# A change to a kernel

A Trainium2 kernel in Tile for eight cores. Each change is traced through the code before it is run; then its result is given, and at the end why.

## The inputs

From the reference program:

~~~python
D_MODEL = 1024
BATCH = 1
SEQ = 512
DEPTH = 1
DEC_BATCH = 1
DEC_SEQ = 1024
PAST_LEN = 128
HEAD_DIM = 64
N_Q_A = 8
N_KV_A = 2
GROUP_A = N_Q_A // N_KV_A
N_HEADS_B = 8
WIDTH_A = N_Q_A * HEAD_DIM
WIDTH_B = N_HEADS_B * HEAD_DIM
MIX_WIDTH = WIDTH_A + WIDTH_B
KV_WIDTH_A = N_KV_A * HEAD_DIM
IN_PROJ_WIDTH = WIDTH_A + 2 * KV_WIDTH_A + 3 * WIDTH_B
Q_BLOCK = 128
GRID_W = 64
ROPE_AXIS_DIM = HEAD_DIM // 2
ROPE_THETA = 10000.0
NA_KH = 8
NA_KW = 16
D_FF = 2816
CONV_W = 3
PLE_DIM = 256
EPS = 1e-6
kernel_name = "hymba_gqa_natten_convffn_ple_encoder"
_drawn_inputs = setup_float32
def setup_float32(seed: int = 0) -> dict:
    key = jax.random.key(0)
    ks = jax.random.split(key, 24)
    f32 = jnp.float32
    def nrm(k, shape, scale):
        return jax.random.normal(k, shape, f32) * scale
    def gain(k, shape):
        return 1.0 + 0.05 * jax.random.normal(k, shape, f32)
    return {
        "x_prompt": nrm(ks[0], (BATCH, SEQ, D_MODEL), 1.0),
        "x_sample": nrm(ks[1], (DEC_BATCH, DEC_SEQ, D_MODEL), 1.0),
        "p_prompt": nrm(ks[2], (DEPTH, BATCH, SEQ, PLE_DIM), 1.0),
        "p_sample": nrm(ks[3], (DEPTH, DEC_BATCH, DEC_SEQ, PLE_DIM), 1.0),
        "attn_norm": gain(ks[4], (DEPTH, D_MODEL)),
        "w_in": nrm(ks[5], (DEPTH, D_MODEL, IN_PROJ_WIDTH), D_MODEL ** -0.5),
        "q_norm_a": gain(ks[6], (DEPTH, HEAD_DIM)),
        "k_norm_a": gain(ks[7], (DEPTH, HEAD_DIM)),
        "rpb_b": nrm(ks[8], (DEPTH, N_HEADS_B, 2 * NA_KH - 1, 2 * NA_KW - 1), 0.1),
        "out_norm_a": gain(ks[9], (DEPTH, WIDTH_A)),
        "out_norm_b": gain(ks[10], (DEPTH, WIDTH_B)),
        "w_out": nrm(ks[11], (DEPTH, MIX_WIDTH, D_MODEL), MIX_WIDTH ** -0.5),
        "ffn_norm": gain(ks[12], (DEPTH, D_MODEL)),
        "w_up": nrm(ks[13], (DEPTH, D_MODEL, 2 * D_FF), D_MODEL ** -0.5),
        "conv_w": nrm(ks[14], (DEPTH, CONV_W, 2 * D_FF), CONV_W ** -0.5),
        "conv_b": nrm(ks[15], (DEPTH, 2 * D_FF), 0.02),
        "w_down": nrm(ks[16], (DEPTH, D_FF, D_MODEL), D_FF ** -0.5),
        "ple_norm": gain(ks[17], (DEPTH, D_MODEL)),
        "w_ple_gate": nrm(ks[18], (DEPTH, D_MODEL, D_MODEL), D_MODEL ** -0.5),
        "w_ple": nrm(ks[19], (DEPTH, PLE_DIM, D_MODEL), PLE_DIM ** -0.5),
        "final_norm": gain(ks[20], (D_MODEL,)),
    }
def setup_float32(seed=0):
    import zlib
    import numpy as np
    out = dict(_drawn_inputs(seed))
    spreads = {}
    factors = {'conv_b': 4.965, 'ple_norm': 21.724}
    for name, (base, spread) in spreads.items():
        noise = np.random.default_rng([zlib.crc32(name.encode()), seed]).standard_normal(out[name].shape)
        drawn = base * np.exp(spread * noise) if base else spread * noise
        out[name] = __import__('jax').numpy.asarray(drawn.astype(out[name].dtype))
    for name, factor in factors.items():
        out[name] = (out[name] * factor).astype(out[name].dtype)
    return out
def setup_inputs():
    return {k: jnp.asarray(v).astype(jnp.bfloat16) for k, v in setup_float32(0).items()}
~~~

## The kernel

This version passes the check below. Parts that the changes do not touch are left out, as marked.

~~~python
import ml_dtypes
import numpy as np
import concourse.bass as bass
from concourse import mybir
AX8 = ("core_a", "core_b", "hbm")
BF = mybir.dt.bfloat16
F32 = mybir.dt.float32
ALU = mybir.AluOpType
ACT = mybir.ActivationFunctionType
AXL = mybir.AxisListType
NEG = -1.0e30
EPS = 1e-6
GROUPS = [list(range(8))]
LIMIT = 50.0
ENGS = (mybir.EngineType.PE, mybir.EngineType.Activation, mybir.EngineType.DVE)
D = 1024
KC = 8
DFF = 2816
NI = 22
NTOT = 196
def input_shard_spec():
    return {
        "rpb_b": (None, AX8, None, None),
        "p_prompt": (None, None, AX8, None),
        "p_sample": (None, None, AX8, None),
    }
def _rope_consts():
    t = np.arange(1024)
    row, col = (t // 64).astype(np.float32), (t % 64).astype(np.float32)
    fr = (10000.0 ** (-np.arange(0, 32, 2, dtype=np.float32) / 32)).astype(np.float32)
    ar, ac = row[:, None] * fr[None], col[:, None] * fr[None]
    cos = np.concatenate([np.cos(ar), np.cos(ar), np.cos(ac), np.cos(ac)], -1)
    sin = np.concatenate([-np.sin(ar), np.sin(ar), -np.sin(ac), np.sin(ac)], -1)
    pack = lambda a: a.reshape(8, 128, 64).transpose(1, 0, 2)
    return np.stack([pack(cos), pack(sin)], 1)
def _mask_consts():
    p = np.arange(128)
    c = 63 - (p % 64)
    ri = p // 64
    kc = np.arange(64)
    cs = np.clip(c - 8, 0, 48)
    ok = (kc[None] >= cs[:, None]) & (kc[None] < cs[:, None] + 16)
    cm = np.where(ok, 0.0, NEG)
    s = np.arange(-4, 6)
    dr = s[None] - ri[:, None]
    rm = np.where((dr >= -4) & (dr <= 3), 0.0, NEG)
    return cm, rm
def kernel(tc, ins, outs):
    nc = tc.nc
    pidv = nc.vector.partition_id()
    pids = nc.sync.partition_id()
    bf = lambda a: np.ascontiguousarray(a).astype(ml_dtypes.bfloat16)
    ident_d = nc.inline_tensor(bf(np.eye(128)), name="c_ident")
    rev = np.zeros((128, 128))
    for r in range(2):
        for c in range(64):
            rev[r * 64 + 63 - c, r * 64 + c] = 1.0
    blk = np.zeros((128, 128))
    blk[:64, :64] = 1.0
    blk[64:, 64:] = 1.0
    rope_d = nc.inline_tensor(bf(_rope_consts().reshape(128, 2 * 8 * 64)), name="c_rope")
    cm, rm = _mask_consts()
    cst_d = nc.inline_tensor(bf(np.concatenate([rev, blk, cm, rm], 1)), name="c_misc")
    pad_d = nc.dram_tensor("rpb_pad", [16, 128], BF)
    seqs = [
        dict(nm="s", ntok=1024, NT=8, blk=128, n=130, x=ins["x_sample"], p=ins["p_sample"], out=outs[1]),
        dict(nm="p", ntok=512, NT=4, blk=64, n=66, x=ins["x_prompt"], p=ins["p_prompt"], out=outs[0]),
    ]
    w_in, w_out, w_up, w_down = ins["w_in"], ins["w_out"], ins["w_up"], ins["w_down"]
    with (
        tc.sbuf_pool(name="perm", bufs=1) as perm,
    ):
        psum_cm = tc.psum_pool(name="psum", bufs=1)
        psum = psum_cm.__enter__()
        def ps_tile(shape, dt=F32):
            return psum.tile(shape, dt, tag="ps", bufs=2, name="ps")
        def st_tile(shape, dt=F32):
            return psum.tile(shape, dt, tag="st", bufs=3, name="st")
        ident = perm.tile([128, 128], BF, name="ident")
        ones = perm.tile([128, 128], BF, name="ones")
        cst = perm.tile([128, 330], BF, name="cst")
        vecs = perm.tile([128, 3, 128], BF, name="vecs")
        vt = perm.tile([128, 3, 128], F32, name="vt")
        nc.vector.memset(ones[:], 1.0)
        epst = perm.tile([128, 1], F32, name="epst")
        nc.vector.memset(epst[:], EPS)
        def dve_rsqrt(out, ms, denom, tag):
            pr_, n_ = out.shape[0], out.shape[1]
            x = perm.tile([128, n_], F32, tag=tag + "x", bufs=1, name="rsx")[0:pr_]
            t = perm.tile([128, n_], F32, tag=tag + "t", bufs=1, name="rst")[0:pr_]
            nc.vector.tensor_scalar(x, ms, 1.0 / denom, EPS, ALU.mult, ALU.add)
            oi, xi = out.bitcast(mybir.dt.int32), x.bitcast(mybir.dt.int32)
            nc.vector.tensor_scalar(oi, xi, 1, None, ALU.arith_shift_right)
            nc.vector.tensor_scalar(oi, oi, -1.0, float(0x5F3759DF), ALU.mult, ALU.add)
            for _ in range(2):
                nc.vector.scalar_tensor_tensor(t, out, -0.5, out, ALU.mult, ALU.mult)
                nc.vector.tensor_tensor(t, t, x, ALU.mult)
                nc.vector.scalar_tensor_tensor(out, t, 1.5, out, ALU.add, ALU.mult)
        nc.scalar.preload_act_table_set("natural_log_exp_and_others")
        def act_rsqrt(out, in_, denom):
            nc.scalar.activation(out, in_, ACT.Ln, scale=1.0 / denom, bias=epst[:])
            nc.scalar.activation(out, out, ACT.Exp, scale=-0.5)
        wout = perm.tile([128, 8, D], BF, tag="wout", name="wout")
        wup_g = [(g * 4, min(4, NI - g * 4)) for g in range(6)]
        wup = [perm.tile([128, KC, 2, cnt * 128], BF, name=f"wup{g}") for g, (i0, cnt) in enumerate(wup_g[:1])]
        def load_wup(g):
            i0, cnt = wup_g[g]
            for hh in range(2):
                c0 = hh * DFF + i0 * 128
                nc.sync.dma_start(out=wup[g][:, :, hh, :], in_=w_up[0, :, c0 : c0 + cnt * 128].rearrange("(k p) c -> p k c", p=128))
        for q in seqs:
            q["pT"] = perm.tile([128, 2, q["blk"]], BF, name="pT" + q["nm"])
        XO = perm.tile([128, KC, NTOT], BF, name="XO")
        RECV = perm.tile([128, 8, NTOT], BF, name="RECV")
        H = perm.tile([128, KC, NTOT], F32, name="H")
        N2 = perm.tile([128, KC, NTOT], BF, name="N2")
        AC = perm.tile([128, NI, NTOT - 2], BF, name="AC")
        seqs[0]["lo"], seqs[1]["lo"] = 0, 130
        def col(k):
            return vt[:, k // 128, k % 128 : k % 128 + 1]
        CW = lambda tap, ch: (tap * 44 + ch) if tap < 2 else (128 + ch)
        CB = lambda ch: 128 + 44 + ch
        GA, GF, GP, GL, GO = 256, 264, 272, 280, 288
        phB_cm = tc.sbuf_pool(name="phB", bufs=1, side="left")
        phB = phB_cm.__enter__()
        phA_cm = tc.sbuf_pool(name="phA", bufs=1, side="right")
        phA = phA_cm.__enter__()
        if True:
            nc.sync.dma_start(out=ident[:], in_=ident_d[:, :])
            win = phA.tile([128, KC, 6, 64], BF, name="win")
            wsrc = w_in[0].rearrange("(k p) c -> p k c", p=128)
            kv = pids // 4
            offs = [pids * 64, 768 + pids * 64, 512 + kv * 64, 1280 + pids * 64, 640 + kv * 64, 1792 + pids * 64]
            for q in seqs:
                q["xn"] = phA.tile([128, q["NT"], D], BF, name="xn" + q["nm"])
            def load_x(q, t, cnt):
                src = q["x"][0, t * 128 : (t + cnt) * 128, :].rearrange("(t p) d -> p t d", p=128)
                nc.sync.dma_start(out=q["xn"][:, t : t + cnt, :], in_=src)
            def load_vec(nm, r0):
                src = ins[nm]
                src = src[0] if len(src.shape) == 2 else src
                nc.scalar.dma_start(out=vecs[r0 : r0 + 8, 2, :], in_=src.rearrange("(r c) -> r c", c=128))
            load_x(seqs[0], 0, 1)
            load_vec("attn_norm", GA - 256)
            for b in range(6):
                nc.sync.dma_start(out=win[:, :, b, :], in_=wsrc[:, :, bass.ds(offs[b], 64)])
            load_x(seqs[0], 1, 1)
            load_x(seqs[0], 2, 2)
            gq = phA.tile([128, 2, 64], BF, name="gq")
            nc.scalar.dma_start(out=gq[:, 0, :], in_=ins["q_norm_a"][0].partition_broadcast(128))
            nc.scalar.dma_start(out=gq[:, 1, :], in_=ins["k_norm_a"][0].partition_broadcast(128))
            rope = phB.tile([128, 4, 512], BF, tag="PBp", bufs=1, name="PBf")[:].rearrange("p a b -> p (a b)")[:, 0:1024].rearrange("p (a b c) -> p a b c", a=2, b=8)
            nc.scalar.dma_start(out=rope.rearrange("p a b c -> p (a b c)"), in_=rope_d[:, :])
            nc.sync.dma_start(out=cst[:], in_=cst_d[:, :])
            load_x(seqs[0], 4, 2)
            load_x(seqs[0], 6, 2)
            load_x(seqs[1], 0, 2)
            load_x(seqs[1], 2, 2)
            for vn, v0 in (("ffn_norm", GF), ("ple_norm", GP), ("final_norm", GL)):
                src = ins[vn]
                src = src[0] if len(src.shape) == 2 else src
                nc.sync.dma_start(out=vecs[v0 - 256 : v0 - 248, 1 + 1, :], in_=src.rearrange("(r c) -> r c", c=128))
            for b, nm in enumerate(("out_norm_a", "out_norm_b")):
                nc.sync.dma_start(out=vecs[32:40, 2, b * 64 : b * 64 + 64], in_=ins[nm][0].rearrange("(r c) -> r c", c=64))
            revm, blkm = cst[:, 0:128], cst[:, 128:256]
            rp = phB.tile([16, 128], BF, name="rp")
# ... lines 167 to 169 left out
            U = phB.tile([128, 14, 64], BF, name="U")
            U2 = phB.tile([128, 10, 64], BF, name="U2")
# ... lines 172 to 176 left out
            for tap in range(3):
                src = ins["conv_w"][0, tap].rearrange("(r c) -> r c", c=128)
                sl = (tap * 44, 0) if tap < 2 else (0, 1)
                nc.sync.dma_start(out=vecs[sl[0] : sl[0] + 44, sl[1], :], in_=src)
            nc.sync.dma_start(out=vecs[44:88, 1, :], in_=ins["conv_b"][0].rearrange("(r c) -> r c", c=128))
            def vec_T(j, rows):
                pt = ps_tile([128, 128], BF)
                nc.tensor.transpose(pt[:, 0:rows], vecs[0:rows, j, :], ident[0:rows, 0:rows])
                nc.vector.tensor_copy(vt[:, j, 0:rows], pt[:, 0:rows])
            ptg = ps_tile([128, 128], BF)
            nc.tensor.transpose(ptg[:, 0:8], vecs[0:8, 2, :], ident[0:8, 0:8])
            vga = phA.tile([128, 8], F32, name="vga")
            nc.vector.tensor_copy(vga[:], ptg[:, 0:8])
            for k in range(KC):
                nc.vector.tensor_scalar(win[:, k], win[:, k], vga[:, k : k + 1], None, ALU.mult)
            nc.vector.tensor_scalar(win[:, :, 1, :], win[:, :, 1, :], 0.125, None, ALU.mult)
            nc.vector.tensor_scalar(gq[:, 0, :], gq[:, 0, :], 0.125, None, ALU.mult)
            gsw = phA.tile([128, 2, 64], BF, name="gsw")
            gv = gq[:].rearrange("p a (b h f) -> p (a b) h f", b=2, h=2)
# ... lines 196 to 198 left out
            CG = phA.tile([128, 8, 2, 64], BF, name="CG")
            SG = phA.tile([128, 8, 2, 64], BF, name="SG")
            for a in range(2):
                nc.vector.tensor_tensor(CG[:, :, a, :], rope[:, 0], gq[:, a : a + 1, :].to_broadcast([128, 8, 64]), ALU.mult)
                nc.vector.tensor_tensor(SG[:, :, a, :], rope[:, 1], gsw[:, a : a + 1, :].to_broadcast([128, 8, 64]), ALU.mult)
            nb_of = {}
            def proj_tiles(q):
                NT, ntok, nm = q["NT"], q["ntok"], q["nm"]
                q["xT"] = phA.tile([128, KC, ntok + 2], BF, name="xT" + nm)
                nc.gpsimd.memset(q["xT"][:, :, 0:1], 0.0)
                nc.gpsimd.memset(q["xT"][:, :, ntok + 1 : ntok + 2], 0.0)
                q["qk"] = phA.tile([128, NT, 2, 2, 64], BF, name="qk" + nm)
                q["V"] = phB.tile([128, NT, 2, 65], BF, name="V" + nm)
                nc.gpsimd.memset(q["V"][:, :, :, 64:65], 1.0)
                q["QK"] = phB.tile([128, 3, ntok], BF, name="QK" + nm)
                nc.gpsimd.memset(q["QK"][64:128, 1, :], 0.0)
                nc.gpsimd.memset(q["QK"][0:64, 2, :], 0.0)
                nb_of[nm] = phB.tile([128, NT, 2], F32, name="nb" + nm)
                q["ssx"] = phA.tile([128, NT], F32, name="ssx" + nm)
                q["rx"] = phA.tile([128, NT], F32, name="rx" + nm)
            junk = phB.tile([128, 8, 768], BF, tag="PBs", bufs=1, name="scr")[:].rearrange("p a b -> p (a b)")[:, 0:D]
            def trans(q, t, on_act):
                xt, xT, ssx, rx = q["xn"][:, t, :], q["xT"], q["ssx"], q["rx"]
                pt = psum.tile([128, KC, 128], BF, tag="st", bufs=3, name="pt")
                for k in range(KC):
                    nc.tensor.transpose(pt[:, k, :], xt[:, k * 128 : (k + 1) * 128], ident[:])
                dst = xT[:, :, 1 + t * 128 : 1 + (t + 1) * 128]
                if on_act:
                    nc.scalar.copy(dst, pt[:])
                else:
                    nc.vector.tensor_copy(dst, pt[:])
                nc.scalar.activation(junk, xt, ACT.Square, accum_out=ssx[:, t : t + 1])
                act_rsqrt(rx[:, t : t + 1], ssx[:, t : t + 1], D)
            def project(q, t):
                xT, rx = q["xT"], q["rx"]
                pp = ps_tile([128, 6, 64])
                for k in range(KC):
                    nc.tensor.matmul(pp[:], lhsT=xT[:, k, 1 + t * 128 : 1 + (t + 1) * 128], rhs=win[:, k], start=k == 0, stop=k == KC - 1)
                nc.vector.tensor_scalar(q["qk"][:, t], pp[:, 0:4, :], rx[:, t : t + 1], None, ALU.mult)
                nc.scalar.activation(q["V"][:, t, :, 0:64], pp[:, 4:6, :], ACT.Copy, scale=rx[:, t : t + 1])
            late = []
            def rope_group(q, g0):
                qk, QK, nb = q["qk"], q["QK"], nb_of[q["nm"]]
                t = g0 + 3
                raw = qk[:, g0 : t + 1, :, 0, :].rearrange("p t a d -> p (t a) d")
                cgv = CG[:, g0 : t + 1].rearrange("p t a d -> p (t a) d")
                sq = phA.tile([128, 8, 64], BF, tag="rsq", bufs=1, name="sq")
                sqb = phA.tile([128, 8, 64], BF, tag="rsqb", bufs=3, name="sqb")
                t1 = phA.tile([128, 8, 64], BF, tag="rt1", bufs=1, name="t1")
                t2 = phA.tile([128, 8, 64], BF, tag="rt2", bufs=1, name="t2")
                rs = phA.tile([128, 8], F32, tag="rrs", bufs=2, name="rs")
                nc.vector.tensor_tensor(sq[:], raw, raw, ALU.mult)
                nc.vector.tensor_reduce(rs[:], sq[:], AXL.X, ALU.add)
                rb = qk[:, g0 : t + 1, :, 1, :].rearrange("p t a d -> p (t a) d")
                nc.gpsimd.tensor_tensor(sqb[:], rb, rb, ALU.mult)
                late.append((nb[:, g0 : t + 1, :].rearrange("p t a -> p (t a)"), sqb[:]))
                act_rsqrt(rs[:], rs[:], 64)
                nc.vector.tensor_tensor(t1[:], raw, cgv, ALU.mult)
                for a in range(2):
                    rv = qk[:, g0 : t + 1, a, 0, :].rearrange("p t (b h f) -> p t b h f", b=2, h=2)
                    gv_ = SG[:, g0 : t + 1, a, :].rearrange("p t (b h f) -> p t b h f", b=2, h=2)
                    ov = t2[:].rearrange("p (t a) (b h f) -> p t a b h f", a=2, b=2, h=2)[:, :, a]
                    for hh in range(2):
                        nc.vector.tensor_tensor(ov[:, :, :, hh, :], rv[:, :, :, 1 - hh, :], gv_[:, :, :, hh, :], ALU.mult)
                nc.vector.tensor_tensor(t1[:], t1[:], t2[:], ALU.add)
                nc.vector.tensor_tensor(raw, t1[:], rs[:].unsqueeze(2).to_broadcast([128, 8, 64]), ALU.mult)
                pq = ps_tile([128, 2, 512], BF)
                for a in range(2):
                    for j in range(4):
                        nc.tensor.transpose(pq[:, a, j * 128 : (j + 1) * 128], qk[:, g0 + j, a].rearrange("p a d -> p (a d)"), ident[:])
                cs = slice(g0 * 128, (t + 1) * 128)
                nc.vector.tensor_copy(QK[0:64, 1, cs], pq[0:64, 1, :])
                nc.vector.tensor_copy(QK[:, 0, cs], pq[:, 0, :])
                nc.vector.tensor_copy(QK[64:128, 2, cs], pq[64:128, 1, :])
            def project_all():
                tiles = [(q, t) for q in seqs for t in range(q["NT"])]
                for q in seqs:
                    proj_tiles(q)
                late.clear()
                for u in range(2):
                    trans(*tiles[u], False)
                for u, (q, t) in enumerate(tiles):
                    if u + 2 < len(tiles):
                        trans(*tiles[u + 2], u % 3 == 2)
                    project(q, t)
                    if u in (4, 8):
                        rope_group(seqs[0], u - 4)
                    if u == 11:
                        rope_group(seqs[1], 0)
                for nb_, sq_ in late:
                    nc.vector.tensor_reduce(nb_, sq_, AXL.X, ALU.add)
            def flag_of():
                m4 = phB.tile([128, 4], F32, name="m4")
                mb = phB.tile([128, 4], BF, name="mb")
                mp = phB.tile([128, 2], F32, name="mp")
                nc.vector.memset(m4[:], 0.0)
                nc.vector.tensor_reduce(m4[:, 0:2], nb_of["s"][:].rearrange("p t a -> p a t"), AXL.X, ALU.max)
                nc.vector.tensor_reduce(mp[:], nb_of["p"][:].rearrange("p t a -> p a t"), AXL.X, ALU.max)
                nc.vector.tensor_tensor(m4[:, 0:2], m4[:, 0:2], mp[:], ALU.max)
                nc.vector.tensor_reduce(m4[0:15, 2:3], rp[0:15, 48:79], AXL.X, ALU.max, apply_absolute_value=True)
                nc.vector.tensor_copy(mb[:], m4[:])
                pm = ps_tile([1, 3, 128], BF)
                for a in range(3):
                    nc.tensor.transpose(pm[:, a, :], mb[:, a : a + 1], ident[:])
                fl = phB.tile([1, 8], F32, name="fl")
                fi = phB.tile([1, 1], mybir.dt.int32, name="fi")
                nc.vector.tensor_reduce(fl[:, 0:3], pm[:], AXL.X, ALU.max)
                nc.vector.scalar_tensor_tensor(fl[:, 3:4], fl[:, 0:1], 64.0, fl[:, 1:2], ALU.mult, ALU.add)
                nc.vector.tensor_scalar(fl[:, 3:4], fl[:, 3:4], LIMIT * 16.0, None, ALU.is_le)
                nc.vector.tensor_scalar(fl[:, 4:5], fl[:, 2:3], 20.0, None, ALU.is_le)
                nc.vector.tensor_tensor(fl[:, 5:6], fl[:, 3:4], fl[:, 4:5], ALU.mult)
                nc.vector.tensor_tensor(fi[:], fl[:, 5:6], safeA[0:1, 2:3], ALU.mult)
                return nc.values_load(fi[0:1, 0:1], engines=ENGS, min_val=0, max_val=1)
            safeA = phB.tile([128, 4], F32, name="safeA")
# ... lines 313 to 315 left out
            TA = phB.tile([128, 6, 128], BF, name="TA")
            TB = phB.tile([128, 6, 128], BF, name="TB")
            def bias_tables():
                for T, ds_ in ((TA, [3, 2, 1, 0, -1, None]), (TB, [None, 1, 0, -1, -2, -3])):
                    st = st_tile([128, 8, 128])
                    for b, d in enumerate(ds_):
                        if d is None:
                            blk_ = U2[:, 0:2, :] if T is TA else U2[:, 8:10, :]
                        else:
                            blk_ = U[:, 2 * d + 6 : 2 * d + 8, :]
                        nc.tensor.matmul(st[:, b, :], lhsT=blk_.rearrange("p a c -> p (a c)"), rhs=revm, start=True, stop=True)
                    nc.scalar.activation(T[:], st[:, 0:6, :], ACT.Exp)
            SEND = phB.tile([128, 8, NTOT], BF, name="SEND")
            for q in seqs:
                q["oc"] = phB.tile([128, q["NT"], 2, 64], BF, name="oc" + q["nm"])
# ... lines 331 to 343 left out
            def attn_fast(q):
                NT, ntok, nm = q["NT"], q["ntok"], q["nm"]
                QK, V, oc = q["QK"], q["V"], q["oc"]
                PA = [phB.tile([128, NT, 512], BF, tag="PA" + nm, bufs=NT // 4, name="PA") for c in range(NT // 4)]
                PB = phB.tile([128, NT, 768 if NT == 8 else 512], BF, tag="PB" + nm, bufs=1, name="PBf")
                rng = []
                for j in range(NT):
# ... lines 351 to 354 left out
                    else:
                        rng.append((j - 2, 8, TB[:, 0 : 10 - j]))
                def a_pair(c, j):
                    st = st_tile([128, 2, 512])
                    for u in range(2):
                        nc.tensor.matmul(st[:, u, :], lhsT=QK[:, 1, (j + u) * 128 : (j + u + 1) * 128], rhs=QK[:, 0, c * 512 : (c + 1) * 512], start=True, stop=True)
                    nc.scalar.activation(PA[c][:, j : j + 2, :], st[:], ACT.Exp)
                def b_keys(j):
                    i0, i1, tab = rng[j]
                    w = (i1 - i0) * 128
                    st = st_tile([128, 1024])
                    for c0 in range(0, w, 512):
                        c1 = min(c0 + 512, w)
                        nc.tensor.matmul(st[:, c0:c1], lhsT=QK[:, 2, j * 128 : (j + 1) * 128], rhs=QK[:, 0, i0 * 128 + c0 : i0 * 128 + c1], start=True, stop=True)
                    nc.scalar.activation(PB[:, j, 0:w], st[:, 0:w], ACT.Exp)
                    nc.vector.tensor_tensor(PB[:, j, 0:w], PB[:, j, 0:w], tab.rearrange("p a c -> p (a c)"), ALU.mult)
                def norm_out(acc, i0, a):
                    rc = phB.tile([128, 4], F32, tag="rcA", bufs=3, name="rcA")
                    nc.vector.reciprocal(rc[:], acc[:, :, 64])
                    nc.vector.tensor_tensor(oc[:, i0 : i0 + 4, a, :], acc[:, :, 0:64], rc[:].unsqueeze(2).to_broadcast([128, 4, 64]), ALU.mult)
                def pv_a(c):
                    acc = ps_tile([128, 4, 65])
                    for i in range(4):
                        for j in range(NT):
                            nc.tensor.matmul(acc[:, i, :], lhsT=PA[c][:, j, i * 128 : (i + 1) * 128], rhs=V[:, j, 0, :], start=j == 0, stop=j == NT - 1)
                    norm_out(acc, 4 * c, 0)
                def pv_b(c):
                    acc = ps_tile([128, 4, 65])
                    for i in range(4 * c, 4 * c + 4):
                        js = [j for j in range(NT) if rng[j][0] <= i < rng[j][1]]
                        for j in js:
                            o = (i - rng[j][0]) * 128
                            nc.tensor.matmul(acc[:, i - 4 * c, :], lhsT=PB[:, j, o : o + 128], rhs=V[:, j, 1, :], start=j == js[0], stop=j == js[-1])
                    norm_out(acc, 4 * c, 1)
                if NT == 8:
                    for j in range(4):
                        a_pair(0, 2 * j)
                        b_keys(j)
                    for j in range(4, 8):
                        b_keys(j)
                        a_pair(1, 2 * j - 8)
                else:
                    for j in range(4):
                        b_keys(j)
                        if j % 2 == 0:
                            a_pair(0, j)
                def values():
                    for c in range(NT // 4):
                        pv_a(c)
                        pv_b(c)
                return values
            def attn_safe(q):
                NT, ntok, nm = q["NT"], q["ntok"], q["nm"]
                QK, V, oc = q["QK"], q["V"], q["oc"]
                scr = phB.tile([128, NT, 768], BF, tag="PBs", bufs=1, name="scr") if NT == 8 else phB.tile([128, 8, 768], BF, tag="PBs", bufs=1, name="scr")
                scr = scr[:].rearrange("p a b -> p (a b)")
                Q2, K2 = scr[0:65, 0:ntok], scr[0:65, 1024 : 1024 + ntok]
                NM = scr[:, 2048 : 2048 + NT * 128].rearrange("p (t d) -> p t d", d=128)
# ... lines 413 to 418 left out
                nmB = phB.tile([128, NT], F32, tag="nmB", bufs=1, name="nmB")
                smB = phB.tile([128, NT], F32, tag="smB", bufs=1, name="smB")
                def s_a(i):
                    st = st_tile([128, ntok])
                    for c0 in range(0, ntok, 512):
                        nc.tensor.matmul(st[:, c0 : c0 + 512], lhsT=QK[0:64, 0, i * 128 : (i + 1) * 128], rhs=QK[0:64, 1, c0 : c0 + 512], start=True, stop=True)
                    nc.vector.tensor_reduce(NM[:, i, 64:65], st[:], AXL.X, ALU.max, negate=True)
                def b_tile(i):
# ... lines 427 to 441 left out
                    P = PBb[i % 2]
# ... lines 443 to 446 left out
                    PT = PTb[i % 2]
# ... lines 448 to 454 left out
                    rc = phB.tile([128, 1], F32, tag="rcB", bufs=3, name="rcB")
                    nc.vector.reciprocal(rc[:], smB[:, i : i + 1])
                    nc.scalar.activation(oc[:, i, 1, :], acc[:], ACT.Copy, scale=rc[:])
                for c in range(NT // 4):
# ... lines 459 to 466 left out
                    PA = phB.tile([128, NT, 512], BF, tag="PA" + nm, bufs=NT // 4, name="PA")
# ... lines 468 to 478 left out
                    rc = phB.tile([128, 4], F32, tag="rcA", bufs=3, name="rcA")
                    nc.vector.reciprocal(rc[:], acc[:, :, 64])
                    nc.vector.tensor_tensor(oc[:, 4 * c : 4 * c + 4, 0, :], acc[:, :, 0:64], rc[:].unsqueeze(2).to_broadcast([128, 4, 64]), ALU.mult)
            project_all()
            bias_tables()
            safe = flag_of()
            for hh in range(2):
                nc.sync.dma_start(out=wout[hh * 64 : hh * 64 + 64], in_=w_out[0, hh * 512 : hh * 512 + 512, :].rearrange("(r p) c -> p r c", p=64))
            load_wup(0)
            pr = perm.tile([128, 4, 256], BF, tag="yt", name="pr")
            for z, q in enumerate(seqs):
                nc.sync.dma_start(out=pr[0 : q["blk"], z], in_=q["p"][0, 0])
            for q in seqs:
                nc.vector.tensor_copy(XO[:, :, q["lo"] : q["lo"] + q["n"]], q["xT"][:, :, bass.ds(pidv * q["blk"], q["n"])])
            phA_cm.__exit__(None, None, None)
            phR_cm = tc.sbuf_pool(name="phR", bufs=1, side="right", reuse_waits="tile")
            phR = phR_cm.__enter__()
            for g in range(1, 5):
                wup.append(phR.tile([128, KC, 2, wup_g[g][1] * 128], BF, name=f"wup{g}"))
                load_wup(g)
            wple = phR.tile([128, 2, D], BF, name="wple")
            nc.sync.dma_start(out=wple[:], in_=ins["w_ple"][0].rearrange("(k p) c -> p k c", p=128))
            values = [attn_fast(q) for q in seqs]
            for q, fn in zip(seqs, values):
                fn()
                to_send(q)
            vec_T(2, 40)
            for k in range(KC):
                nc.vector.tensor_scalar(wout[:, k, :], wout[:, k, :], col(GO + k), None, ALU.mult)
            with tc.If(safe < 1, preferred_fallthrough_block=True):
                for q in seqs:
                    attn_safe(q)
                    to_send(q)
            with tc.collective(replica_groups=GROUPS, shared_outs=[RECV[:]], sems=1) as cc:
                (sem,) = cc.sems
                inc = cc.remote_dma_broadcast_einops(RECV[:], SEND[:], remote_sem=sem, rearrange="R p S n -> S p R n")
                cc.wait_inc(sem, inc, acquire=[RECV[:]])
            phB_cm.__exit__(None, None, None)
            phL_cm = tc.sbuf_pool(name="phL", bufs=1, side="left", reuse_waits="tile")
# ... lines 518 to 521 left out
            def ps_tile(shape, dt=F32):
                return psum2.tile(shape, dt, tag="pb", bufs=4, name="pb")
            def pp_tile(shape, dt=F32):
                return psum2.tile(shape, dt, tag="pp", bufs=4, name="pp")
            def vec_T(j, rows):
                pt = pp_tile([128, 128], BF)
                nc.tensor.transpose(pt[:, 0:rows], vecs[0:rows, j, :], ident[0:rows, 0:rows])
                nc.vector.tensor_copy(vt[:, j, 0:rows], pt[:, 0:rows])
            vec_T(0, 88)
            vec_T(1, 88)
            for z, q in enumerate(seqs):
                pt = pp_tile([128, 2, 128], BF)
                for k in range(2):
                    nc.tensor.transpose(pt[:, k, 0 : q["blk"]], pr[0 : q["blk"], z, k * 128 : (k + 1) * 128], ident[0 : q["blk"], 0 : q["blk"]])
                nc.vector.tensor_copy(q["pT"][:, :, 0 : q["blk"]], pt[:, :, 0 : q["blk"]])
            wup.append(phL.tile([128, KC, 2, wup_g[5][1] * 128], BF, name="wup5"))
            nc.vector.tensor_copy(wup[5][:, 0, :, 0], RECV[:, 0, 0:2])
            load_wup(5)
            wdn = [phL.tile([128, cnt, D], BF, name=f"wdn{g}") for g, (i0, cnt) in enumerate(wup_g)]
            for g, (i0, cnt) in enumerate(wup_g):
                nc.sync.dma_start(out=wdn[g][:], in_=w_down[0, i0 * 128 : (i0 + cnt) * 128, :].rearrange("(i p) c -> p i c", p=128))
            PL = [phL.tile([128, KC, q["blk"]], BF, name="PL" + q["nm"]) for q in seqs]
            for m in range(KC):
                ps = ps_tile([128, 2, 128])
                for z, q in enumerate(seqs):
                    for k in range(2):
                        nc.tensor.matmul(ps[:, z, 0 : q["blk"]], lhsT=wple[:, k, m * 128 : (m + 1) * 128], rhs=q["pT"][:, k, :], start=k == 0, stop=k == 1)
                    if z:
                        nc.scalar.copy(PL[z][:, m, :], ps[:, z, 0 : q["blk"]])
                    else:
                        nc.vector.tensor_copy(PL[z][:, m, :], ps[:, z, 0 : q["blk"]])
# ... lines 553 to 555 left out
            def ones_sum(pn, sq, m, lag=2):
                if m >= lag:
                    nc.tensor.matmul(pn, lhsT=ones[:], rhs=sq[:, m - lag, :], start=m == lag, stop=False)
                if m == KC - 1:
                    for k in range(KC - lag, KC):
                        nc.tensor.matmul(pn, lhsT=ones[:], rhs=sq[:, k, :], start=False, stop=k == KC - 1)
            def stage_out():
# ... lines 563 to 568 left out
                r = perm.tile([128, n], F32, tag="nr", bufs=2, name="nr")
# ... lines 570 to 584 left out
                r = perm.tile([128, n], F32, tag="nr", bufs=2, name="nr")
# ... lines 586 to 591 left out
            def ffn(i, lo, n):
# ... lines 593 to 598 left out
                for hh in range(2):
                    ch = hh * NI + i
                    tt = perm.tile([128, 194], BF, tag=f"cv{hh}", bufs=3, name="cv")[:, 0 : n - 2]
# ... lines 602 to 607 left out
                gg = perm.tile([128, 194], BF, tag="gg", bufs=3, name="gg")[:, 0 : n - 2]
                nc.scalar.activation(gg, res[1], ACT.Gelu_apprx_tanh)
                nc.gpsimd.tensor_tensor(AC[:, i, lo : lo + n - 2], res[0], gg, ALU.mult)
            def stage_end(q):
# ... lines 612 to 617 left out
                def square(m):
                    if nm == "s":
                        nc.gpsimd.tensor_tensor(sq[:, m, :], h2[:, m, :], h2[:, m, :], ALU.mult)
                    else:
                        nc.scalar.activation(sq[:, m, :], h2[:, m, :], ACT.Square)
                def gained(m, g):
                    if nm == "s":
                        nc.scalar.activation(hb[:, m, :], h2[:, m, :], ACT.Copy, scale=col(g + m))
                    else:
                        nc.vector.tensor_scalar(hb[:, m, :], h2[:, m, :], col(g + m), None, ALU.mult)
# ... lines 628 to 636 left out
                r = perm.tile([128, m_], F32, tag="nr" + nm, bufs=1, name="nr")
# ... lines 638 to 640 left out
                for m0 in range(0, KC, 2):
# ... lines 642 to 646 left out
                    gt = perm.tile([128, 2, m_], F32, tag="gt" + nm, bufs=2, name="gt")
# ... lines 648 to 651 left out
                for m in range(KC):
                    hb2 = perm.tile([128, m_], BF, tag="hb" + nm, bufs=3, name="hb")
                    sq2 = perm.tile([128, m_], BF, tag="sq" + nm, bufs=3, name="sq")
# ... lines 655 to 657 left out
                    else:
                        nc.vector.tensor_scalar(hb2[:], h2[:, m, :], col(GL + m), None, ALU.mult)
                        nc.scalar.activation(sq2[:], h2[:, m, :], ACT.Square)
                    nc.tensor.transpose(pt[0:m_, m, :], hb2[:], ident[:])
                    nc.tensor.matmul(pn[0:m_, :], lhsT=sq2[:], rhs=ones[:, 0:1], start=m == 0, stop=m == KC - 1)
                r2 = perm.tile([128, 1], F32, tag="r2" + nm, bufs=1, name="r2")
                dve_rsqrt(r2[0:m_], pn[0:m_], D, "nu" + nm)
                yt = perm.tile([128, D], BF, tag="yt", name="yt") if nm == "s" else XO[:].rearrange("p a b -> p (a b)")[:, 0:D]
                nc.vector.tensor_scalar(yt[0:m_, 0:640], pt[0:m_, 0:5].rearrange("p k c -> p (k c)"), r2[0:m_], None, ALU.mult)
                nc.scalar.activation(yt[0:m_, 640:1024], pt[0:m_, 5:8].rearrange("p k c -> p (k c)"), ACT.Copy, scale=r2[0:m_])
                ya = wup[1 if nm == "s" else 2][0:m_].rearrange("p a b c -> p (a b c)").rearrange("p (r f) -> p r f", r=8)
                with tc.collective(replica_groups=GROUPS, shared_outs=[ya], sems=1) as cc:
                    (sem,) = cc.sems
                    inc = cc.remote_dma_broadcast_einops(ya, yt[0:m_, :], remote_sem=sem, repeat="R p f -> S p R f")
                    cc.wait_inc(sem, inc, acquire=[ya])
                nc.sync.dma_start(out=q["out"][0].rearrange("(r p) c -> p r c", p=m_), in_=ya)
            stage_out()
            wg = perm.tile([128, KC, D], BF, tag="wout", name="wg")
            nc.sync.dma_start(out=wg[:], in_=ins["w_ple_gate"][0].rearrange("(k p) c -> p k c", p=128))
            for i in range(NI):
                ffn(i, 0, NTOT)
# ... lines 679 to 684 left out
~~~

## The check

Each version is built for the chip and then run in the instruction-level simulator with its race detector on. The run must end, and the outputs must be finite and agree with the reference within bounds. A version can fail by a data race, a semaphore race, a deadlock, NaN or inf, wrong values, a read of memory that it has not written, or a refusal by the build. The simulator fills memory that was never written with NaN and refuses most reads of bytes that still belong to an earlier tile. Tile gives a tile its slot at its first write; tiles of one tag take their slots in the order in which the code first writes them, while other ready work may be reordered; a deadlock over slots is found when the kernel is built.

## Change 1, to the kernel above

~~~diff
--- before.py
+++ after.py
@@ -62,6 +62,10 @@
     cm, rm = _mask_consts()
     cst_d = nc.inline_tensor(bf(np.concatenate([rev, blk, cm, rm], 1)), name="c_misc")
     pad_d = nc.dram_tensor("rpb_pad", [16, 128], BF)
+    edge = np.ones((8, 4), np.float32)
+    edge[0, 0::2] = 0.0
+    edge[7, 1::2] = 0.0
+    edge_d = nc.inline_tensor(edge, name="c_edge")
     seqs = [
         dict(nm="s", ntok=1024, NT=8, blk=128, n=130, x=ins["x_sample"], p=ins["p_sample"], out=outs[1]),
         dict(nm="p", ntok=512, NT=4, blk=64, n=66, x=ins["x_prompt"], p=ins["p_prompt"], out=outs[0]),
@@ -96,13 +100,12 @@
                 nc.vector.scalar_tensor_tensor(t, out, -0.5, out, ALU.mult, ALU.mult)
                 nc.vector.tensor_tensor(t, t, x, ALU.mult)
                 nc.vector.scalar_tensor_tensor(out, t, 1.5, out, ALU.add, ALU.mult)
-        nc.scalar.preload_act_table_set("natural_log_exp_and_others")
         def act_rsqrt(out, in_, denom):
             nc.scalar.activation(out, in_, ACT.Ln, scale=1.0 / denom, bias=epst[:])
             nc.scalar.activation(out, out, ACT.Exp, scale=-0.5)
         wout = perm.tile([128, 8, D], BF, tag="wout", name="wout")
         wup_g = [(g * 4, min(4, NI - g * 4)) for g in range(6)]
-        wup = [perm.tile([128, KC, 2, cnt * 128], BF, name=f"wup{g}") for g, (i0, cnt) in enumerate(wup_g[:1])]
+        wup = [perm.tile([128, KC, 2, cnt * 128], BF, name=f"wup{g}") for g, (i0, cnt) in enumerate(wup_g[:2])]
         def load_wup(g):
             i0, cnt = wup_g[g]
             for hh in range(2):
@@ -126,36 +129,30 @@
         phA_cm = tc.sbuf_pool(name="phA", bufs=1, side="right")
         phA = phA_cm.__enter__()
         if True:
-            nc.sync.dma_start(out=ident[:], in_=ident_d[:, :])
+            nc.scalar.dma_start(out=ident[:], in_=ident_d[:, :])
             win = phA.tile([128, KC, 6, 64], BF, name="win")
             wsrc = w_in[0].rearrange("(k p) c -> p k c", p=128)
+            xa = phA.tile([128, D], BF, name="xa")
+            xb = phA.tile([64, D], BF, name="xb")
+            for h in range(2):
+                nc.sync.dma_start(out=xa[h * 64 : h * 64 + 64], in_=seqs[0]["x"][0, bass.ds(h * 512 + pids * 64, 64), :])
+            nc.sync.dma_start(out=xb[:], in_=seqs[1]["x"][0, bass.ds(pids * 64, 64), :])
             kv = pids // 4
             offs = [pids * 64, 768 + pids * 64, 512 + kv * 64, 1280 + pids * 64, 640 + kv * 64, 1792 + pids * 64]
-            for q in seqs:
-                q["xn"] = phA.tile([128, q["NT"], D], BF, name="xn" + q["nm"])
-            def load_x(q, t, cnt):
-                src = q["x"][0, t * 128 : (t + cnt) * 128, :].rearrange("(t p) d -> p t d", p=128)
-                nc.sync.dma_start(out=q["xn"][:, t : t + cnt, :], in_=src)
             def load_vec(nm, r0):
                 src = ins[nm]
                 src = src[0] if len(src.shape) == 2 else src
                 nc.scalar.dma_start(out=vecs[r0 : r0 + 8, 2, :], in_=src.rearrange("(r c) -> r c", c=128))
-            load_x(seqs[0], 0, 1)
             load_vec("attn_norm", GA - 256)
+            nc.scalar.preload_act_table_set("natural_log_exp_and_others")
             for b in range(6):
                 nc.sync.dma_start(out=win[:, :, b, :], in_=wsrc[:, :, bass.ds(offs[b], 64)])
-            load_x(seqs[0], 1, 1)
-            load_x(seqs[0], 2, 2)
             gq = phA.tile([128, 2, 64], BF, name="gq")
             nc.scalar.dma_start(out=gq[:, 0, :], in_=ins["q_norm_a"][0].partition_broadcast(128))
             nc.scalar.dma_start(out=gq[:, 1, :], in_=ins["k_norm_a"][0].partition_broadcast(128))
             rope = phB.tile([128, 4, 512], BF, tag="PBp", bufs=1, name="PBf")[:].rearrange("p a b -> p (a b)")[:, 0:1024].rearrange("p (a b c) -> p a b c", a=2, b=8)
             nc.scalar.dma_start(out=rope.rearrange("p a b c -> p (a b c)"), in_=rope_d[:, :])
             nc.sync.dma_start(out=cst[:], in_=cst_d[:, :])
-            load_x(seqs[0], 4, 2)
-            load_x(seqs[0], 6, 2)
-            load_x(seqs[1], 0, 2)
-            load_x(seqs[1], 2, 2)
             for vn, v0 in (("ffn_norm", GF), ("ple_norm", GP), ("final_norm", GL)):
                 src = ins[vn]
                 src = src[0] if len(src.shape) == 2 else src
@@ -187,8 +184,48 @@
             nc.tensor.transpose(ptg[:, 0:8], vecs[0:8, 2, :], ident[0:8, 0:8])
             vga = phA.tile([128, 8], F32, name="vga")
             nc.vector.tensor_copy(vga[:], ptg[:, 0:8])
+            junk = phB.tile([128, 8, 768], BF, tag="PBs", bufs=1, name="scr")[:].rearrange("p a b -> p (a b)")
+            ssx = phA.tile([128, 2], F32, name="ssx")
+            rx = phA.tile([128, 2], F32, name="rx")
+            mine = phA.tile([128, 3, KC, 64], BF, name="mine")
+            G = [phA.tile([128, 8, KC, 64], BF, name=f"G{g}") for g in range(3)]
+            nc.scalar.activation(junk[:, 0:D], xa[:], ACT.Square, accum_out=ssx[:, 0:1])
+            act_rsqrt(rx[:, 0:1], ssx[:, 0:1], D)
+            nc.vector.tensor_scalar(xa[:], xa[:], rx[:, 0:1], None, ALU.mult)
+            pta = psum.tile([128, KC, 128], BF, tag="st", bufs=3, name="pt")
             for k in range(KC):
-                nc.vector.tensor_scalar(win[:, k], win[:, k], vga[:, k : k + 1], None, ALU.mult)
+                nc.tensor.transpose(pta[:, k, :], xa[:, k * 128 : (k + 1) * 128], ident[:])
+            for h in range(2):
+                nc.vector.tensor_tensor(mine[:, h], pta[:, :, h * 64 : h * 64 + 64], vga[:].unsqueeze(2).to_broadcast([128, KC, 64]), ALU.mult)
+            nc.scalar.activation(junk[0:64, D : 2 * D], xb[:], ACT.Square, accum_out=ssx[0:64, 1:2])
+            act_rsqrt(rx[0:64, 1:2], ssx[0:64, 1:2], D)
+            nc.vector.tensor_scalar(xb[:], xb[:], rx[0:64, 1:2], None, ALU.mult)
+            ptb = psum.tile([128, KC, 128], BF, tag="st", bufs=3, name="pt")
+            for k in range(KC):
+                nc.tensor.transpose(ptb[:, k, 0:64], xb[:, k * 128 : (k + 1) * 128], ident[0:64, 0:64])
+            nc.vector.tensor_tensor(mine[:, 2], ptb[:, :, 0:64], vga[:].unsqueeze(2).to_broadcast([128, KC, 64]), ALU.mult)
+            with tc.collective(replica_groups=GROUPS, shared_outs=[g[:] for g in G], sems=3) as cc:
+                incs = []
+                for g in range(3):
+                    incs.append(cc.remote_dma_broadcast_einops(G[g][:].rearrange("p r k t -> p r (k t)"), mine[:, g].rearrange("p k t -> p (k t)"), remote_sem=cc.sems[g], repeat="R p f -> S p R f"))
+                for g in range(3):
+                    cc.wait_inc(cc.sems[g], incs[g], acquire=[G[g][:]])
+            nc.vector.tensor_copy(wout[:, 0, 0:2], G[0][:, 0, 0, 0:2])
+            xr = AC[:].rearrange("p a b -> p (a b)")
+            xrs, xrp, xre = xr[:, 0:D], xr[0:64, D : 2 * D], xr[0:4, 2 * D : 3 * D]
+            edges = perm.tile([4, 1], F32, name="edges")
+            nc.vector.tensor_copy(xr[:, 0:2], G[0][:, 0, 0, 2:4])
+            with nc.allow_non_contiguous_dma(reason="four factors"):
+                nc.sync.dma_start(out=edges[:], in_=edge_d[bass.ds(pids, 1), :].rearrange("a b -> b a"))
+            nc.sync.dma_start(out=xrs, in_=seqs[0]["x"][0, bass.ds(pids * 128, 128), :])
+            nc.sync.dma_start(out=xrp, in_=seqs[1]["x"][0, bass.ds(pids * 64, 64), :])
+            for z, q in enumerate(seqs):
+                for e, o in enumerate((q["ntok"] - 1, q["blk"])):
+                    row = (pids * q["blk"] + o) % q["ntok"]
+                    nc.sync.dma_start(out=xre[2 * z + e : 2 * z + e + 1], in_=q["x"][0, bass.ds(row, 1), :])
+            warm = ps_tile([128, 384])
+            for z in range(10):
+                nc.tensor.matmul(warm[:], lhsT=ident[:], rhs=junk[:, 0:384], start=True, stop=True)
             nc.vector.tensor_scalar(win[:, :, 1, :], win[:, :, 1, :], 0.125, None, ALU.mult)
             nc.vector.tensor_scalar(gq[:, 0, :], gq[:, 0, :], 0.125, None, ALU.mult)
             gsw = phA.tile([128, 2, 64], BF, name="gsw")
@@ -204,9 +241,6 @@
             nb_of = {}
             def proj_tiles(q):
                 NT, ntok, nm = q["NT"], q["ntok"], q["nm"]
-                q["xT"] = phA.tile([128, KC, ntok + 2], BF, name="xT" + nm)
-                nc.gpsimd.memset(q["xT"][:, :, 0:1], 0.0)
-                nc.gpsimd.memset(q["xT"][:, :, ntok + 1 : ntok + 2], 0.0)
                 q["qk"] = phA.tile([128, NT, 2, 2, 64], BF, name="qk" + nm)
                 q["V"] = phB.tile([128, NT, 2, 65], BF, name="V" + nm)
                 nc.gpsimd.memset(q["V"][:, :, :, 64:65], 1.0)
@@ -214,28 +248,14 @@
                 nc.gpsimd.memset(q["QK"][64:128, 1, :], 0.0)
                 nc.gpsimd.memset(q["QK"][0:64, 2, :], 0.0)
                 nb_of[nm] = phB.tile([128, NT, 2], F32, name="nb" + nm)
-                q["ssx"] = phA.tile([128, NT], F32, name="ssx" + nm)
-                q["rx"] = phA.tile([128, NT], F32, name="rx" + nm)
-            junk = phB.tile([128, 8, 768], BF, tag="PBs", bufs=1, name="scr")[:].rearrange("p a b -> p (a b)")[:, 0:D]
-            def trans(q, t, on_act):
-                xt, xT, ssx, rx = q["xn"][:, t, :], q["xT"], q["ssx"], q["rx"]
-                pt = psum.tile([128, KC, 128], BF, tag="st", bufs=3, name="pt")
-                for k in range(KC):
-                    nc.tensor.transpose(pt[:, k, :], xt[:, k * 128 : (k + 1) * 128], ident[:])
-                dst = xT[:, :, 1 + t * 128 : 1 + (t + 1) * 128]
-                if on_act:
-                    nc.scalar.copy(dst, pt[:])
-                else:
-                    nc.vector.tensor_copy(dst, pt[:])
-                nc.scalar.activation(junk, xt, ACT.Square, accum_out=ssx[:, t : t + 1])
-                act_rsqrt(rx[:, t : t + 1], ssx[:, t : t + 1], D)
             def project(q, t):
-                xT, rx = q["xT"], q["rx"]
+                g = G[t // 4] if q["nm"] == "s" else G[2]
+                j = t % 4
                 pp = ps_tile([128, 6, 64])
                 for k in range(KC):
-                    nc.tensor.matmul(pp[:], lhsT=xT[:, k, 1 + t * 128 : 1 + (t + 1) * 128], rhs=win[:, k], start=k == 0, stop=k == KC - 1)
-                nc.vector.tensor_scalar(q["qk"][:, t], pp[:, 0:4, :], rx[:, t : t + 1], None, ALU.mult)
-                nc.scalar.activation(q["V"][:, t, :, 0:64], pp[:, 4:6, :], ACT.Copy, scale=rx[:, t : t + 1])
+                    nc.tensor.matmul(pp[:], lhsT=g[:, 2 * j : 2 * j + 2, k, :], rhs=win[:, k], start=k == 0, stop=k == KC - 1)
+                nc.scalar.copy(q["qk"][:, t], pp[:, 0:4, :])
+                nc.vector.tensor_copy(q["V"][:, t, :, 0:64], pp[:, 4:6, :])
             late = []
             def rope_group(q, g0):
                 qk, QK, nb = q["qk"], q["QK"], nb_of[q["nm"]]
@@ -262,7 +282,7 @@
                         nc.vector.tensor_tensor(ov[:, :, :, hh, :], rv[:, :, :, 1 - hh, :], gv_[:, :, :, hh, :], ALU.mult)
                 nc.vector.tensor_tensor(t1[:], t1[:], t2[:], ALU.add)
                 nc.vector.tensor_tensor(raw, t1[:], rs[:].unsqueeze(2).to_broadcast([128, 8, 64]), ALU.mult)
-                pq = ps_tile([128, 2, 512], BF)
+                pq = st_tile([128, 2, 512], BF)
                 for a in range(2):
                     for j in range(4):
                         nc.tensor.transpose(pq[:, a, j * 128 : (j + 1) * 128], qk[:, g0 + j, a].rearrange("p a d -> p (a d)"), ident[:])
@@ -275,16 +295,10 @@
                 for q in seqs:
                     proj_tiles(q)
                 late.clear()
-                for u in range(2):
-                    trans(*tiles[u], False)
                 for u, (q, t) in enumerate(tiles):
-                    if u + 2 < len(tiles):
-                        trans(*tiles[u + 2], u % 3 == 2)
                     project(q, t)
-                    if u in (4, 8):
-                        rope_group(seqs[0], u - 4)
-                    if u == 11:
-                        rope_group(seqs[1], 0)
+                    if u % 4 == 3:
+                        rope_group(q, t - 3)
                 for nb_, sq_ in late:
                     nc.vector.tensor_reduce(nb_, sq_, AXL.X, ALU.add)
             def flag_of():
@@ -387,7 +401,11 @@
                             nc.tensor.matmul(acc[:, i - 4 * c, :], lhsT=PB[:, j, o : o + 128], rhs=V[:, j, 1, :], start=j == js[0], stop=j == js[-1])
                     norm_out(acc, 4 * c, 1)
                 if NT == 8:
-                    for j in range(4):
+                    a_pair(0, 0)
+                    b_keys(0)
+                    a_pair(0, 2)
+                    b_keys(1)
+                    for j in range(2, 4):
                         a_pair(0, 2 * j)
                         b_keys(j)
                     for j in range(4, 8):
@@ -485,17 +503,15 @@
             for hh in range(2):
                 nc.sync.dma_start(out=wout[hh * 64 : hh * 64 + 64], in_=w_out[0, hh * 512 : hh * 512 + 512, :].rearrange("(r p) c -> p r c", p=64))
             load_wup(0)
+            load_wup(1)
             pr = perm.tile([128, 4, 256], BF, tag="yt", name="pr")
             for z, q in enumerate(seqs):
                 nc.sync.dma_start(out=pr[0 : q["blk"], z], in_=q["p"][0, 0])
-            for q in seqs:
-                nc.vector.tensor_copy(XO[:, :, q["lo"] : q["lo"] + q["n"]], q["xT"][:, :, bass.ds(pidv * q["blk"], q["n"])])
             phA_cm.__exit__(None, None, None)
             phR_cm = tc.sbuf_pool(name="phR", bufs=1, side="right", reuse_waits="tile")
             phR = phR_cm.__enter__()
-            for g in range(1, 5):
+            for g in range(2, 5):
                 wup.append(phR.tile([128, KC, 2, wup_g[g][1] * 128], BF, name=f"wup{g}"))
-                load_wup(g)
             wple = phR.tile([128, 2, D], BF, name="wple")
             nc.sync.dma_start(out=wple[:], in_=ins["w_ple"][0].rearrange("(k p) c -> p k c", p=128))
             values = [attn_fast(q) for q in seqs]
@@ -527,6 +543,18 @@
                 pt = pp_tile([128, 128], BF)
                 nc.tensor.transpose(pt[:, 0:rows], vecs[0:rows, j, :], ident[0:rows, 0:rows])
                 nc.vector.tensor_copy(vt[:, j, 0:rows], pt[:, 0:rows])
+            nc.scalar.activation(xre, xre, ACT.Copy, scale=edges[:])
+            for z, q in enumerate(seqs):
+                px = ps_tile([128, KC, 128], BF)
+                src = (xrs, xrp)[z]
+                for k in range(KC):
+                    nc.tensor.transpose(px[:, k, 0 : q["blk"]], src[:, k * 128 : (k + 1) * 128], ident[0 : q["blk"], 0 : q["blk"]])
+                nc.vector.tensor_copy(XO[:, :, q["lo"] + 1 : q["lo"] + 1 + q["blk"]], px[:, :, 0 : q["blk"]])
+            px = ps_tile([128, KC, 4], BF)
+            for k in range(KC):
+                nc.tensor.transpose(px[:, k, :], xre[:, k * 128 : (k + 1) * 128], ident[0:4, 0:4])
+            for z, q in enumerate(seqs):
+                nc.vector.tensor_copy(XO[:, :, q["lo"] : q["lo"] + q["n"] : q["n"] - 1], px[:, :, 2 * z : 2 * z + 2])
             vec_T(0, 88)
             vec_T(1, 88)
             for z, q in enumerate(seqs):
@@ -535,8 +563,9 @@
                     nc.tensor.transpose(pt[:, k, 0 : q["blk"]], pr[0 : q["blk"], z, k * 128 : (k + 1) * 128], ident[0 : q["blk"], 0 : q["blk"]])
                 nc.vector.tensor_copy(q["pT"][:, :, 0 : q["blk"]], pt[:, :, 0 : q["blk"]])
             wup.append(phL.tile([128, KC, 2, wup_g[5][1] * 128], BF, name="wup5"))
-            nc.vector.tensor_copy(wup[5][:, 0, :, 0], RECV[:, 0, 0:2])
-            load_wup(5)
+            nc.vector.tensor_copy(wup[2][:, 0, :, 0], RECV[:, 0, 0:2])
+            for g in range(2, 6):
+                load_wup(g)
             wdn = [phL.tile([128, cnt, D], BF, name=f"wdn{g}") for g, (i0, cnt) in enumerate(wup_g)]
             for g, (i0, cnt) in enumerate(wup_g):
                 nc.sync.dma_start(out=wdn[g][:], in_=w_down[0, i0 * 128 : (i0 + cnt) * 128, :].rearrange("(i p) c -> p i c", p=128))
@@ -665,7 +694,7 @@
                 yt = perm.tile([128, D], BF, tag="yt", name="yt") if nm == "s" else XO[:].rearrange("p a b -> p (a b)")[:, 0:D]
                 nc.vector.tensor_scalar(yt[0:m_, 0:640], pt[0:m_, 0:5].rearrange("p k c -> p (k c)"), r2[0:m_], None, ALU.mult)
                 nc.scalar.activation(yt[0:m_, 640:1024], pt[0:m_, 5:8].rearrange("p k c -> p (k c)"), ACT.Copy, scale=r2[0:m_])
-                ya = wup[1 if nm == "s" else 2][0:m_].rearrange("p a b c -> p (a b c)").rearrange("p (r f) -> p r f", r=8)
+                ya = wup[2 if nm == "s" else 3][0:m_].rearrange("p a b c -> p (a b c)").rearrange("p (r f) -> p r f", r=8)
                 with tc.collective(replica_groups=GROUPS, shared_outs=[ya], sems=1) as cc:
                     (sem,) = cc.sems
                     inc = cc.remote_dma_broadcast_einops(ya, yt[0:m_, :], remote_sem=sem, repeat="R p f -> S p R f")
~~~

### Trace

1. Hunks in order.
   - Host constant `edge` [8,4] fp32.
   - `preload_act_table_set` moves later; `wup[1]` moves into `perm`.
   - `ident` loads on the scalar queue; `xa` [128,1024] and `xb` [64,1024] replace `xn`.
   - New block: `junk` (tag "PBs"), norm, transposes (tag "st"), `mine`, `G[0..2]`, a collective with three semaphores, guard copies into `wout` and `AC`, edge loads, `warm` (tag "ps").
   - `xT`, `trans` and the old `ssx`/`rx` go; `project` reads `G`; `pq` moves to tag "st"; the rope schedule changes.
   - The `attn_fast` loop is unrolled for j=0,1.
   - `load_wup(1)` is early, groups 2 to 5 late; the XO copy from `xT` goes.
   - XO is built from `xrs`, `xrp`, `xre` after the `RECV` collective; the guard moves to `wup[2]`; `ya` moves to `wup[2]`/`wup[3]`.

2. Token order. Core r loads `h * 512 + pids * 64`, 64 rows for each h, into partitions h*64 onward of `xa`. `mine[:, h]` takes `pta[:, :, h * 64 : h * 64 + 64]`. The pattern "R p f -> S p R f" puts sender r at `G[h][:, r]`, so it holds tokens h*512+64r onward. `project` for t=0 takes G[0] senders 0,1: tokens 0..127. For t=5: G[1], j=1, senders 2,3: 512+128 = 640..767, which is tile 5. For t=7: senders 6,7 of G[1], 896..1023. For prompt t=3: senders 6,7 of G[2], 384..511. The `lhsT` is [128,2,64], 128 columns in two runs 512 elements apart; all later dims step inside the partition.

3. Scale. The old code multiplied `win` by the gain and the product by `rx`. Now `xa` and `xb` are multiplied by `rx` and the transposed values by `vga`. `vga[p,k]` is gain k*128+p, matching `pta[p,k,:]`. The 0.125 on block 1 of `win` remains, and `pp` is copied unscaled. Values agree apart from bf16 rounding.

4. Do the 64-partition calls have legal operands? `act_rsqrt(rx[0:64, 1:2], ssx[0:64, 1:2], D)` passes `bias=epst[:]`, an AP naming 128 partitions, beside a 64-partition input. The hardware form is a start address and one active-channel count, as the Trainium skill's SBUF page states, so partitions 0..63 of `epst` are read, all written by the memset. Whether the builder compares the partition counts is not printed. This stays a small open risk. The tensor_scalar uses `rx[0:64, 1:2]`, matched. `mine[:, 2]` is eight blocks of 128 features by 64 tokens from `ptb[:, :, 0:64]`, every element written by eight transposes with `ident[0:64, 0:64]`. Each VectorE instruction here has one PSUM tensor at most.

5. PSUM. "st" slots hold 4 KiB, two banks: 3×2 plus "ps" 2×1 gives 8 banks. `pta`, `ptb` and `pq` are 8×128×2 = 2 KiB, one bank each. `warm` is 384×4 = 1536 bytes, within one bank; ten start matmuls overwrite it and nothing reads it, so its slot frees after the tenth. `rhs=junk[:, 0:384]` was written by the first Square over 128 partitions.

6. Could tag "PBs" with one buffer lock? `junk` is last read by `warm`, before `PB` of sequence s is written. `junk` needs nothing from `PB`, so no cycle arises. The largest column used is 2048 of 6144.

7. The collective. Each G tile has its own semaphore and increment, and each wait names its own pair. `mine` is written whole before the sends: h=0, h=1 and 2. The waits acquire each G, and reads in `project` follow. Every core runs this collective ahead of the branch, so the cores meet the collectives in one order. `mine` and `G` lie in phA, later reused under `reuse_waits="tile"`; Tile's release depends on all accessors, the sends included.

8. Rope. u=3 calls (s,0), u=7 (s,4), u=11 is prompt t=3, so (p,0). Each follows its four `project` calls. Three `sqb` slots serve three groups until the late reductions. `V` columns 0..63 come from `pp[:, 4:6]`, column 64 from the memset. The unrolled attention start issues a(0,0), b0, a(0,2), b1, which is the old sequence.

9. Edges. For core 0, `row` with o = ntok-1 is the last token and `edge[0, 0::2]` zeroes rows 0 and 2. For core 3 of s: rows (384+1023)%1024 = 383 and 384+128 = 512, the neighbours of 384..511, both with factor 1. For core 7: (896+128)%1024 = 0, zeroed by `edge[7, 1::2]`. Prompt core 7: (448+64)%512 = 0, zeroed likewise. `xre` rows are 2z+e, matching the transposed [4,1] factors. The scale AP `edges[:]` has four partitions like `xre`.

10. Borrowing `AC`: 22×194 = 4268 elements hold 3072. `xrs`, `xrp` and `xre` occupy disjoint columns. Only `xrs` overlaps the guard copy, so the others may load earlier into the untouched tile; harmless. The `ffn` writes of `AC` come after the transposes that read it, a WAR Tile tracks on that tile.

11. Does XO get every column? Sequence s: 1..128 from `px`, then `XO[:, :, 0:130:129]` gives 0 and 129. Prompt: lo=130, n=66: 131..194, then 130 and 195. All 196 are covered. Both `px` shapes use the redefined `ps_tile` in psum2, 2 KiB at most per one-bank slot; the omitted lines before it open psum2, as the unchanged uses of it show. A 4-column bf16 transpose starts at k*8 bytes with an even count, so the pair rule in the Trainium skill's PSUM page is met. The old zero columns of `xT` are replaced by the zero factors.

12. Weights. `wup` gets 0 and 1 in `perm`, 2 to 4 in phR, then 5 in phL; the indices agree. The guard into `wup[2][:, 0, :, 0]` hits both halves, so both group 2 loads wait for `RECV`, and sync queue order then issues 3 to 5 behind them. `ya` needs 8×1024 = 8192 elements; `wup[2]` and `wup[3]` each have 8×2×512 = 8192. Early `load_wup(1)` fills the `perm` tile. The guard on `wout` precedes the two loads that fill all of it.

13. Space. phA loses 24576 + 24640 bytes and gains 24576 + 3072 + 4096 plus small tiles, a fall near 17 KB; `perm` gains 16384. In the later phases `wup[1]` leaves phR for `perm`, so only `edges` is new.

14. Weighing. No certain fault was found. The open points are the 128-partition bias with a 64-partition activation and the register modulo in `row`, both builder matters. The riskiest new access is the remote write into G read by `project`, closed by `cc.wait_inc(cc.sems[g], incs[g], acquire=[G[g][:]])`. The forecast is a pass, with a build refusal as the main alternative.

Verdict before the run: it passes the check (chance of passing: 77 in 100).

### Result

The version was refused by the build.

~~~text
AssertionError: activation bias partition size mismatch: AP[0] has 128 partitions, AP[1] has 64 partitions
~~~

## Trying a fix

Step 4 named this as an open risk. The 128 is `epst[:]` and the 64 is the operand `ssx[0:64, 1:2]`. The builder compares the two counts, so the helper has to slice its bias to `out`; that serves every caller of `act_rsqrt`.

~~~diff
--- before.py
+++ after.py
@@ -102,5 +102,5 @@
                 nc.vector.scalar_tensor_tensor(out, t, 1.5, out, ALU.add, ALU.mult)
         def act_rsqrt(out, in_, denom):
-            nc.scalar.activation(out, in_, ACT.Ln, scale=1.0 / denom, bias=epst[:])
+            nc.scalar.activation(out, in_, ACT.Ln, scale=1.0 / denom, bias=epst[0 : out.shape[0]])
             nc.scalar.activation(out, out, ACT.Exp, scale=-0.5)
         wout = perm.tile([128, 8, D], BF, tag="wout", name="wout")
~~~

The bias now has 64 partitions for `xb` and 128 for the other printed callers, starting at partition 0 as `rx` and `ssx` do. Values and space are unchanged. The refusal stopped the build early, so later new lines are untested: the modulo in `row`, the edge loads, the space left after `wup[1]` moved into `perm`, and the G collective. A pass remains more likely than not. Chance of passing: 68 in 100.

The patched version was refused by the build.

~~~text
AssertionError: matmul: the stationary operand (lhsT) lowers to [[4096, 128], [512, 2], [1, 64]], which must be a [K, M] pattern with exactly one free dimension (got 3 dims including the partition dim); slice or rearrange lhsT so its free dims merge (the compiler back end: "RHS AP can only have one free dimension")
~~~

### A second try, on top of the first

The first fault is gone, and one it hid now shows. In `project`, `lhsT=g[:, 2 * j : 2 * j + 2, k, :]` keeps 4096 elements per partition row, then two senders 8*64 = 512 elements apart, then 64 tokens. With k fixed between sender and token, the two runs cannot merge, so [512, 2] and [1, 64] are two free dimensions where the build allows one. Step 2 counted these runs and accepted them; the change set the fault off by replacing the contiguous `xT` slice. A repair can supply 128 adjacent tokens for each k in the same order. Merging a tile's two sender blocks locally leaves the collective as it is. New buffers would strain a space total that falls by only about 1 KB, so `N2` and `XO` serve, alternately.

~~~diff
--- before.py
+++ after.py
@@ -252,7 +252,9 @@
                 g = G[t // 4] if q["nm"] == "s" else G[2]
                 j = t % 4
+                xc = (N2, XO)[t % 2]
+                nc.vector.tensor_copy(xc[:, :, 0:128].rearrange("p k (s t) -> p s k t", s=2), g[:, 2 * j : 2 * j + 2])
                 pp = ps_tile([128, 6, 64])
                 for k in range(KC):
-                    nc.tensor.matmul(pp[:], lhsT=g[:, 2 * j : 2 * j + 2, k, :], rhs=win[:, k], start=k == 0, stop=k == KC - 1)
+                    nc.tensor.matmul(pp[:], lhsT=xc[:, k, 0:128], rhs=win[:, k], start=k == 0, stop=k == KC - 1)
                 nc.scalar.copy(q["qk"][:, t], pp[:, 0:4, :])
                 nc.vector.tensor_copy(q["V"][:, t, :, 0:64], pp[:, 4:6, :])
~~~

Each stationary operand is now one run of 128 elements, sender 2j's 64 tokens before sender 2j+1's. The copy has three free dimensions and waits for G through `acquire`. Both borrowed tiles hold 196 columns, and Tile orders their reuse two tiles later and the later writes of `XO`. `N2` is likely free until left-out lines. No space is added. The modulo, the edge loads and the collective remain untested, so a pass is likely but not sure. Chance of passing: 66 in 100.

The patched version passed the check.

The run confirms both refusals are gone and the whole program agrees with the reference; the patched version was not run on a chip. The patch cures the fault: each stationary operand really is one run. It gives up reading G directly, adding a VectorE copy per tile and waits on reused buffers. That `N2` is free rests on left-out lines. Another place to mend is the layout of `G`, tokens beside senders.

## Why change 1 failed

The first deciding rule comes from the first message: the bias must span as many partitions as the activation. Before the change every printed call of `act_rsqrt` used 128 partitions, which protected the same line there.

The second rule comes from the second message: outside `perf_mode=DoubleRow`, a matmul's stationary operand must lower to a [K, M] pattern with exactly one free dimension, once the free dims that can merge have merged. The old slice of `xT` met it, since 128 tokens lay side by side for each k. In `G` the sender index stands outside k.

On a chip. The build refuses this version, so no program exists and nothing reaches a chip.

The trace in hindsight. Step 4 reached the exact operand: "passes `bias=epst[:]`, an AP naming 128 partitions, beside a 64-partition input". It then argued from the encoding's single active-channel count on the Trainium skill's SBUF page that partitions 0 to 63 would be read. That describes what an encoded instruction carries, not what the builder accepts, and the mismatch was taken for "a small open risk". Step 14 then ranked it below a pass.

The printed code hinted otherwise. Its per-partition operands follow the size of their partners: `r2[0:m_]` beside `yt[0:m_, ...]`, `rx[0:64, 1:2]` beside `xb[:]`, and `[0:pr_]` in `dve_rsqrt`.

Step 2 described the second fault too, "128 columns in two runs 512 elements apart", but tested only that the later dims stay inside the partition. It did not ask whether a stationary operand may have two free dimensions, and step 14 left it off the open points. The other open point there, the modulo in `row`, was accepted by the build, as the pass of the patched version shows.

Step 12 also claims that sync queue order puts the loads of groups 3 to 5 behind group 2. Tile may reorder other ready work, so only the group 2 wait on the guard copy follows from the code; nothing here turned on it.

To carry over. When a helper written for 128 partitions gets its first call on fewer, check each fixed per-partition operand inside it, such as an activation bias, against the new partition count. When a change gives a matmul's stationary operand a new layout, check that its free dimensions merge into one, besides checking token order and partitions.
